# A change to a kernel

A Trainium2 kernel in raw Bass. Each change is traced through the code before it is run; then its result is given, and at the end why.

## The inputs

From the reference program:

~~~python
D_MODEL = 1024
BATCH = 1
SEQ = 512
DEPTH = 1
HEAD_DIM = 64
HEADS_PER_GROUP = 4
DILATED_GROUPS = ((128, 1), (512, 4), (2048, 16))
N_GROUPS = len(DILATED_GROUPS)
N_ATTN_HEADS = N_GROUPS * HEADS_PER_GROUP
ATTN_WIDTH = N_ATTN_HEADS * HEAD_DIM
ATTN_OUT_WIDTH = HEADS_PER_GROUP * HEAD_DIM
ROT_DIM = HEAD_DIM // 4
ROPE_THETA = 500000.0
BLOCK = 128
POOL_WINDOWS = (2, 4, 8, 16)
POOL_GROUP_WIDTH = 128
POOL_WIDTH = len(POOL_WINDOWS) * POOL_GROUP_WIDTH
N_BRANCHES = 2
IN_WIDTH = 3 * ATTN_WIDTH + POOL_WIDTH + N_BRANCHES * D_MODEL
D_FF = 2816
RMS_EPS = 1e-6
DEPTH_2 = 2
CHUNK = 64
N_MIXERS = 2
N_HEADS = 16
HEAD_DIM_2 = D_MODEL // N_HEADS
IDX_HEADS = 8
IDX_DIM = 64
TOPK_MAX = 256
Q_BLOCK = 128
ROPE_THETA_2 = 10000.0
SSM_GROUP = 16
N_GROUPS_2 = D_MODEL // SSM_GROUP
SSM_STATE = 64
CONV_W = 3
EPS = 1e-6
NEG = -1e30
N_ATTN = (DEPTH_2 + 1) // 2
N_SSM = DEPTH_2 // 2
IN_COLS = 3 * D_MODEL + IDX_HEADS * IDX_DIM + IDX_DIM + IDX_HEADS
def setup_inputs(seed=0):
    out = dict(first_inputs(seed))
    for name, value in second_inputs(seed + 1).items():
        if name != "x":
            out[name + "_2"] = value
    return out
def setup_inputs(seed=0):
    import zlib
    import numpy as np
    out = dict(_drawn_inputs(seed))
    spreads = {}
    factors = {'ffn1_norm': 5.332,
     'mix_norm': 5.013,
     'pool_scale': 5.573,
     'ffn2_norm': 6.749,
     'norm_mix_2': 8.0,
     'norm_ffn_2': 6.393,
     'attn_q_gain_2': 8.0,
     'attn_k_gain_2': 8.0,
     'ssm_a_re_2': 64.0,
     'ssm_a_im_2': 35.64,
     'ssm_log_dt_2': 43.32,
     'ssm_b_re_2': 46.888,
     'ssm_b_im_2': 48.896,
     'ssm_c_re_2': 46.64,
     'ssm_c_im_2': 51.92,
     'ffn_conv_b_2': 6.872}
    for name, (base, spread) in spreads.items():
        noise = np.random.default_rng([zlib.crc32(name.encode()), seed]).standard_normal(out[name].shape)
        drawn = base * np.exp(spread * noise) if base else spread * noise
        out[name] = __import__('jax').numpy.asarray(drawn.astype(out[name].dtype))
    for name, factor in factors.items():
        out[name] = (out[name] * factor).astype(out[name].dtype)
    return out
~~~

## The kernel

This version passes the check below. Parts that the changes do not touch are left out, as marked.

~~~python
from contextlib import ExitStack
import numpy as np
import concourse.bass as bass
from concourse import mybir
F32 = mybir.dt.float32
I32 = mybir.dt.int32
ALU = mybir.AluOpType
ACT = mybir.ActivationFunctionType
AX = mybir.AxisListType
P = 128
T = 512
D = 1024
KC = D // P
F = 2816
FC = F // P
NB = T // P
EPS = 1e-6
RING = 4
WCOL = 256
# ... lines 20 to 22 left out
NP = FC // 2
HALF = T // 2
HD = 64
# ... lines 26 to 42 left out
def shape_constants():
# ... lines 44 to 71 left out
    first = band & (kj >= P)
# ... lines 73 to 101 left out
VROWS = {}
VTILES = 6
def vector_rows():
    at = 0
# ... lines 106 to 108 left out
        VROWS[name] = at
# ... lines 110 to 116 left out
def vector_columns(inputs):
# ... lines 118 to 127 left out
    for name in ("attn_q_gain_2", "attn_k_gain_2"):
        gain = np.asarray(inputs[name]).reshape(2, HD // 2)
# ... lines 130 to 139 left out
INNER = ((2, 3, 4), (2, 3, 4), (2, 3), (2, 3))
# ... lines 141 to 186 left out
NORM_OF_FFN = (0, 2, 5, 7)
# ... lines 188 to 252 left out
UNITS = attention_units()
def build(nc, a, out, stop=None):
    ctx = ExitStack()
    with ctx:
        def sb(name, shape, dt=F32):
            return ctx.enter_context(nc.sbuf_tensor(name, shape, dt))
        def sem(name):
            return ctx.enter_context(nc.semaphore(name))
        xT = sb("xT", [P, KC, T])
        hT = sb("hT", [P, KC, T])
        ring = sb("ring", [P, RING, SLOT])
        const = sb("const", [P, NCONST])
        vcol = sb("vcol", [P, VTILES, P])
        mod = sb("mod", [P, 96])
        modg = sb("modg", [P, 32])
        poolw = sb("poolw", [P, 4, P])
# ... lines 269 to 275 stand in the diff
        extra = sb("extra", [P, 3 * P])
        ps = ctx.enter_context(nc.psum_tensor("ps", [P, 8, T], F32))
        def C(name, rows=P):
            lo, hi = CONST[name]
            return const[0:rows, lo:hi]
        def vec(name, k):
            row = VROWS[name] + k
            if name == "ffn_conv_w_2":
# ... lines 284 to 290 stand in the diff
            def __init__(self, start=0):
                self.at = start
            def take(self, n):
                self.at += n
                assert self.at <= 24576, self.at
                return phase[:, self.at - n:self.at]
        gT = phase[:, 0:FC * T]
        cond_row = phase[:, 20480:20480 + D]
        ada_slab = [phase[:, 21504 + j * D:21504 + (j + 1) * D] for j in range(3)]
        u2 = sb("u2", [P, 2, HALF])
        hx = phase[:, FC * T:FC * T + 3 * (KC // 2) * HALF].rearrange("p (s c t) -> p s c t", s=3, c=KC // 2)
        quadrants = [act_t[:, 2 * w:2 * w + 2, :].rearrange("p j t -> p (j t)") for w in range(2)]
        convolved = [[sq[:, 0, :], sq[:, 1, :]], [acc[:, :], rs[:, :]]]
# ... lines 304 to 310 left out
        def inner_pieces(k):
            flat = [phase[:, FC * T - 4 * P:FC * T], poolw[:, :, :].rearrange("p g d -> p (g d)"), masks[:, 0:12 * P]]
            if k < 2:
                flat += [sq[:, :, :].rearrange("p j t -> p (j t)"), acc[:, :], rs[:, :]]
            else:
                flat += [phase[:, RING_TOP:RING_TOP + 16 * P]]
            return [x[:, at:at + 2 * P].rearrange("p (c x) -> p c x", c=2) for x in flat
                    for at in range(0, x.shape[1], 2 * P)]
# ... lines 319 to 327 left out
        def gx(r, s):
            at = FC * T + 3 * (KC // 2) * HALF + 3 * HALF * r if r < 8 else FC * T + 3 * HALF * (r - 8)
            return phase[:, at + HALF * s:at + HALF * (s + 1)]
# ... lines 331 to 360 left out
        w_loaded = [sem(f"w_loaded{i}") for i in range(RING)]
        tile_done = sem("tile_done")
        x_ready = sem("x_ready")
        sq_ready = sem("sq_ready")
        sq_added = sem("sq_added")
        sum_done = sem("sum_done")
        root_done = sem("root_done")
        rinv_done = sem("rinv_done")
        spread_done = sem("spread_done")
        sq2_ready = sem("sq2_ready")
        sq2_added = sem("sq2_added")
        gains2_done = sem("gains2_done")
# ... lines 373 to 430 left out
        def load_slot(sp, n, src, dst_cols=None):
            if n >= RING:
                sp.wait_ge(tile_done, FREES[n - RING])
            _, c, w = src.shape
            dst = ring[:, n % RING, 0:c * w].rearrange("p (c w) -> p c w", c=c)
            sp.dma_start(dst, src).then_inc(w_loaded[n % RING], 16)
# ... lines 437 to 443 left out
        def strassen_loads(sp, k, wa, wb, wd, b_off, after_first=None, before_down=None):
            n0 = SLOT0[f"ffn{k}"]
            wa, wb, wd = feat(wa), feat(wb), feat(wd)
            for b in range(NP):
                load_slot(sp, n0 + 2 * b, wa[:, :, b * WCOL:(b + 1) * WCOL])
                load_slot(sp, n0 + 2 * b + 1, wb[:, :, b_off + b * WCOL:b_off + (b + 1) * WCOL])
                if b == 1 and after_first is not None:
# ... lines 451 to 459 left out
        def wtile(n, c, chunks, lo, hi):
            width = {KC: WCOL, FC // 2: WCOL}[chunks]
# ... lines 462 to 464 left out
        def down_pe(pe, k, after_half=None):
            n0, e0 = SLOT0[f"ffn{k}"], TILE0[f"ffn{k}"]
            norm, p0 = NORM_OF_FFN[k], FC * k
            nd = n0 + FC
            for q in range(4):
                for s in range(2):
                    slot_wait(pe, nd + 2 * q + s)
                    for t in range(2):
                        m = 2 * q + t
                        if s == 0 and q >= 2:
                            pe.wait_ge(x_ready, KC * norm + m - 3)
# ... lines 476 to 596 left out
        def strassen_up_pe(pe, k):
            n0, e0 = SLOT0[f"ffn{k}"], TILE0[f"ffn{k}"]
            norm, h0 = NORM_OF_FFN[k], h_before(NORM_OF_FFN[k])
# ... lines 600 to 603 left out
            def inner(p, w, name):
# ... lines 605 to 617 left out
                if p == 1 and name in ("P5", "P6", "P7", "P4"):
                    if w == 4:
                        pe.wait_ge(last_mixed, 4 * k + ("P5", "P6", "P4", "P7").index(name) + 1)
                    else:
                        pe.wait_ge(in_mixed, 8 * k + 2 * ("P5", "P6", "P7", "P4").index(name) + 2)
# ... lines 623 to 672 left out
        def strassen_down_pe(pe, k, between=None):
# ... lines 674 to 678 left out
            for q in range(KC // 2):
                bank_of = {name: 4 * (q % 2) + b for name, b in
                           (("P1", 0), ("P2", 0), ("P6", 1), ("P7", 2), ("P4", 2), ("P5", 3), ("P3", 3))}
                for half, names in enumerate((("P1", "P6", "P7", "P5"), ("P2", "P4", "P3"))):
                    for g, (lo, hi) in enumerate(GROUPS):
                        n, last = n0 + 3 * q + g, hi == NP
# ... lines 685 to 727 left out
        def first_step(dve, k, w, step):
# ... lines 729 to 741 left out
            else:
                dst, b = ((c21, bank + 2), (c12, bank + 3))[step - 4]
                ins = dve.tensor_tensor(dst, u, ps[:, b, 0:HALF], ALU.add)
            ins.then_inc(quad, 1)
        def pair_step(dve, k, p, step):
# ... lines 747 to 757 left out
            def add(dst, x, y):
                dve.tensor_tensor(dst, x, y, ALU.add).then_inc(quad, 1)
# ... lines 760 to 842 left out
        def g_mix_last_dve(dve, k):
            last = (4, "P3") if 4 in INNER[k] else (1, "P4")
            dve.wait_ge(tile_done, TILE0[f"ffn{k}"] + EVENTS[k][("up", NP - 1) + last])
# ... lines 846 to 850 left out
        def strassen_silu_act(act, k, after=lambda p: None):
            e0, p0 = TILE0[f"ffn{k}"], FC * k
            def first(p, w):
# ... lines 854 to 895 left out
        def strassen_silu_dve(dve, k, after=lambda p: None):
# ... lines 897 to 907 left out
            for p in range(NP):
# ... lines 909 to 920 left out
                else:
                    for step in range(1, 26):
# ... lines 923 to 925 left out
                        if step in SLAB_BEHIND:
                            ada_slab_dve(dve, k, 4 * p - 2 + SLAB_BEHIND.index(step))
# ... lines 928 to 934 left out
        def strassen_down_act(act, k, after=lambda q: None):
# ... lines 936 to 944 left out
        def strassen_residual_dve(dve, k, factor, add=None):
            e0 = TILE0[f"ffn{k}"]
            u, c22 = u2[:, 0, :], u2[:, 1, :]
            for q in range(KC // 2):
# ... lines 949 to 953 left out
                def quadrant(tile, t, x):
                    dst = xT[:, tile, t * HALF:(t + 1) * HALF]
                    return dve.scalar_tensor_tensor(dst, x, factor(tile), dst, ALU.mult, ALU.add)
# ... lines 957 to 959 left out
                one, two = 2 * q + 1, 2 * q
# ... lines 961 to 965 left out
                quadrant(two, 0, u).then_inc(quad, 1)
                quadrant(one, 1, u).then_inc(quad, 1)
# ... lines 968 to 977 left out
                quadrant(two, 1, c22).then_inc(quad, 1)
                slab(3)
                done("P2")
                quadrant(one, 0, ps[:, bank, 0:HALF]).then_inc(quad, 1)
                done("P4")
                quadrant(two, 0, ps[:, bank + 2, 0:HALF]).then_inc(x_ready, 1)
                if q and add is not None:
                    add(2 * q - 1)
                done("P3")
# ... lines 987 to 992 stand in the diff
            o = nth(n)
            if n:
                act.wait_ge(x_ready, KC * (n - 1) + m + 1)
# ... lines 996 to 1053 stand in the diff
            keep_warm(pe, NORM_BANK + 1, WARM[1])
            pe.wait_ge(rinv_done, RINV[nth(n)])
# ... lines 1056 to 1071 stand in the diff
            def to_order(x):
# ... lines 1073 to 1080 stand in the diff
            if o:
                dve.wait_ge(spread_done, SPREADS[o] - 1)
            spread_dve(dve, rs, "rinv").then_inc(rinv_done, 1)
            dve.wait_ge(spread_done, SPREADS[o])
            for c in range(KC):
                dve.scalar_tensor_tensor(to_order(hT[:, c, :]), from_natural(xT[:, c, :]), gain(c),
                                         from_natural(ps[:, NORM_BANK + 1, :]), ALU.mult, ALU.mult)\
                    .then_inc(signal, 1)
        def square_final(act, m):
            if m == 0:
                act.wait_ge(gated, 2 * FC)
            if m >= 2:
                act.wait_ge(sq2_added, m - 1)
            act.activation(sq2[:, m % 2, :], xT[:, m, :], ACT.Square, scale=vec("final_norm", m))\
                .then_inc(sq2_ready, 1)
        def add_square_final(dve, m):
            dve.wait_ge(sq2_ready, m + 1)
            if m == 0:
                dve.tensor_copy(acc2, sq2[:, 0, :]).then_inc(sq2_added, 1)
            else:
                dve.wait_ge(sq2_added, m)
# ... lines 1102 to 1119 stand in the diff
                at[0] += 1
# ... lines 1121 to 1142 stand in the diff
                                         ALU.mult, ALU.mult).then_inc(h_scaled, 1)
            dve.wait_ge(spread_done, 5)
# ... lines 1145 to 1151 stand in the diff
            for c in range(KC):
                act.wait_ge(h_scaled, first + c + 1)
                act.activation(hT[:, c, :], hT[:, c, :], ACT.Identity, bias=shift(c)).then_inc(h_ready, 1)
                if after is not None:
                    after(c)
        SLABS = 6 * KC
        def cond_load(act, l):
            act.dma_start(cond_row, a["c_2"].to_broadcast([P, D])).then_inc(cond_loaded, 16)
# ... lines 1160 to 1172 left out
        def ada_slab_dve(dve, l, s):
# ... lines 1174 to 1178 left out
            dve.tensor_tensor_reduce(slab, slab, cond, 1.0, vcol[:, 1, at:at + 1], ALU.mult, ALU.add,
                                     mod[:, at:at + 1]).then_inc(ada_step, 1)
        def ada_mod_dve(dve, l):
            dve.wait_ge(ada_step, SLABS * (l + 1))
            for part, name in ((1, "norm_mix_2"), (4, "norm_ffn_2")):
                row = VROWS[name] + KC * l
                dve.scalar_tensor_tensor(modg[:, KC * (2 * l + part // 4):KC * (2 * l + part // 4 + 1)],
                                         mod[:, (6 * l + part) * KC:(6 * l + part + 1) * KC], 1.0,
                                         vcol[:, 0, row:row + KC], ALU.add, ALU.mult).then_inc(mod_done, 1)
# ... lines 1188 to 1193 left out
        def out_combine_pool(pool, at, n, q, steps=range(4)):
# ... lines 1195 to 1210 left out
        def out_mix_dve(dve, at, c, b11, b12, b21, b22, t1, t2, t4, steps=range(4)):
# ... lines 1212 to 1222 left out
        def outputs_pe(pe, at, n0, x0, right, first):
            banks = {"P1": 0, "P2": 0, "P6": 1, "P7": 2, "P4": 2, "P5": 3, "P3": 3}
            for q in range(KC // 2):
                n, i = n0 + q, 28 * at + 7 * q
                for name in ("P1", "P6", "P7", "P5", "P2", "P4", "P3"):
# ... lines 1228 to 1244 left out
                    for c in range(KC // 2):
                        if q == 0 and name == "P1":
                            first(c)
                        elif q == 0:
                            pe.wait_ge(o_mixed, 4 * (KC // 2 * at + c + 1))
                        mm = pe.matmul(ps[:, out_bases(q) + banks[name], 0:HALF], left[:, c], right(name, c),
                                       start=(name in ("P1", "P6", "P7", "P5") and c == 0), stop=(c == KC // 2 - 1),
                                       skip_group_check=True)
# ... lines 1253 to 1264 left out
        def outputs_dve(dve, at, norm, e, factor):
            u, c22 = u2[:, 0, :], u2[:, 1, :]
            for q in range(KC // 2):
                bank, one, two = out_bases(q), 2 * q + 1, 2 * q
                def step(n):
                    return 28 * at + 7 * q + n
                def done(n):
                    dve.wait_ge(tile_done, e + 7 * q + n)
                def quadrant(tile, t, x):
                    dst = xT[:, tile, t * HALF:(t + 1) * HALF]
                    return dve.scalar_tensor_tensor(dst, x, factor(tile), dst, ALU.mult, ALU.add)
# ... lines 1276 to 1279 left out
                quadrant(two, 0, u).then_inc(o_quad, 1)
                quadrant(one, 1, u).then_inc(o_quad, 1)
# ... lines 1282 to 1287 left out
                quadrant(two, 1, c22).then_inc(o_quad, 1)
                done(5)
                quadrant(one, 0, ps[:, bank, 0:HALF]).then_inc(o_quad, 1)
                done(6)
# ... lines 1292 to 1300 stand in the diff
                to, of = part * 32, (part ^ 1) * 32
                act.activation(dst[to:to + 32], src[of:of + 32], ACT.Copy).then_inc(signal, 1)
        e1, n1 = TILE0["mix1"], SLOT0["mix1"]
        E_SLOTS, E_PZ, E_BR, E_OUT1 = 12, 110, 114, 130
# ... lines 1305 to 1328 left out
        def mix1_first_values(pe, c):
# ... lines 1330 to 1333 left out
            for i in range(NB):
# ... lines 1335 to 1340 left out
        def mix1_norm_pe(pe):
# ... lines 1342 to 1344 left out
            mix1_first_values(pe, 2)
            mix1_first_values(pe, 3)
            pe.wait_ge(rinv_done, RINV[1])
            pe.matmul(ps[:, NORM_BANK + 1, :], C("ones"), rs[:, :], start=True, stop=True).then_inc(spread_done, 1)
# ... lines 1349 to 1356 stand in the diff
            dve.wait_ge(spread_done, SPREADS[1] - 1)
            spread_dve(dve, rs, "rinv").then_inc(rinv_done, 1)
            dve.wait_ge(spread_done, SPREADS[1])
            for c in range(KC):
                if c < KC - 1:
                    dve.wait_ge(v_chunks, c + 1)
                else:
                    dve.wait_ge(tile_done, e1 + NB)
                dve.tensor_tensor(hT[:, c, :], hT[:, c, :], ps[:, NORM_BANK + 1, :], ALU.mult).then_inc(h_ready, 1)
        def mix1_pe(pe):
            def gemm(out, n, t, src, chunks=KC, first=None):
                for c in range(chunks):
                    if first is not None:
                        first(c)
                    mm = pe.matmul(out, wtile(n, c, KC, t * P, (t + 1) * P), src(c),
# ... lines 1372 to 1389 left out
            def part(s, name, banks):
# ... lines 1391 to 1405 left out
                for c in range(KC // 2):
                    mm = pe.matmul(ps[:, bank, 0:HALF], left[:, c], right[name](c),
                                   start=(name in ("P1", "P6", "P7", "P5") and c == 0), stop=(c == KC // 2 - 1),
                                   skip_group_check=True)
                mm.then_inc(tile_done, 1)
            for s in range(6):
                base = 4 if s % 2 == 0 else 0
                for name in PRODUCTS:
                    if s == 1 and name in ("P1", "P6", "P7", "P5"):
                        pe.wait_ge(evac1, 9 + PRODUCTS.index(name))
# ... lines 1416 to 1545 left out
        def mix1_act(act):
            act.wait_ge(rinv_done, RINV[1] - 1)
# ... lines 1548 to 1554 left out
            def first(s, bank):
# ... lines 1556 to 1575 left out
            for u in range(NU + 1):
# ... lines 1577 to 1583 left out
                if u < NU:
                    act.wait_ge(s_soft, 3 * u + 3)
                    act.activation(s1[:, u % 2, :], s1[:, u % 2, :], ACT.Exp, scale=HD ** -0.5).then_inc(s_exp, 1)
# ... lines 1587 to 1589 left out
                if u % 2 == 0 and g >= 1:
                    act.wait_ge(m_quad, 5 * (6 + g))
                    one, two = gates[2 * g - 2], gates[2 * g - 1]
                    act.activation(one[:, HALF:], one[:, HALF:], ACT.Exp, scale=-1.0).then_inc(m_gexp, 1)
                    act.activation(two, two, ACT.Exp, scale=-1.0).then_inc(m_gexp, 1)
                if u % 2 == 0 and u < NU:
                    first(6 + g, 0)
                if u % 2 == 1:
                    act.wait_ge(tile_done, e1 + E_SLOTS + 7 * (6 + g) + 5)
                    act.activation(gates[2 * g][:, 0:HALF], ps[:, 0, 0:HALF], ACT.Exp, scale=-1.0).then_inc(m_gexp, 1)
            act.wait_ge(s_strow, 1)
            for k in range(6):
                dst, src = rows[k], ps[0:HPG, 2 + k, :]
                if k >= 2:
                    dst, src = by_residue(dst), natural(src)
                act.activation(dst, src, ACT.Copy).then_inc(s_stc, 1)
            for g in range(G1):
                act.wait_ge(s_w, 3 + g)
                act.activation(rows[2 * g], rows[2 * g], ACT.Exp, scale=HD ** -0.5).then_inc(s_wexp, 1)
# ... lines 1609 to 1611 left out
            for g in range(4):
                act.wait_ge(s_py, g + 1)
                act.activation(hT[:, g, :], ps[:, g % 2, :], ACT.Identity, scale=vec("pool_scale", g)).then_inc(s_pyc, 1)
        def mix1_dve(dve):
# ... lines 1616 to 1676 left out
            def soft(u):
                s, m, _, mask, b = parts(u)
# ... lines 1679 to 1685 left out
                dve.tensor_reduce(m, s, AX.X, ALU.max).then_inc(s_soft, 1)
                dve.wait_ge(s_soft, 3 * u + 2)
                dve.tensor_tensor(s, s, m.unsqueeze(2).to_broadcast([P, b, T // b]), ALU.subtract).then_inc(s_soft, 1)
            def total(u):
                s, _, l, _, _ = parts(u)
                dve.wait_ge(s_exp, u + 1)
                dve.tensor_reduce(l, s, AX.X, ALU.add).then_inc(s_sum, 1)
            def gate(u):
# ... lines 1694 to 1696 left out
                dve.reciprocal(gates[u], gates[u]).then_inc(s_gate, 1)
            for u in range(NU + 2):
# ... lines 1699 to 1707 left out
                if u >= 2 and (u == NU + 1 or (UNITS[u - 2][0], UNITS[u - 2][1] // 2) !=
                               (UNITS[u - 1][0], UNITS[u - 1][1] // 2)):
                    g, h, _ = UNITS[u - 2]
                    o = 3 * (h // 2) + g
                    dve.wait_ge(s_pv, u - 1)
                    dst, src = og1[:, o, :], ps[:, 2 + o % 2, :]
                    if g:
                        dst, src = by_residue(dst), natural(src)
                    dve.tensor_copy(dst, src).then_inc(s_og, 1)
                if u < NU:
                    one, two = gates[u // 2 * 2], gates[u // 2 * 2 + 1]
# ... lines 1719 to 1738 left out
            dve.reciprocal(tot, tot).then_inc(s_w, 1)
# ... lines 1740 to 1754 left out
            for m in range(KC):
# ... lines 1756 to 1758 left out
                dve.tensor_tensor(act_t[:, m % 2, :], ps[:, m % 2, :], gates[KC + m], ALU.mult).then_inc(s_merge, 1)
# ... lines 1760 to 1775 left out
        def mix1_pool(pool):
# ... lines 1777 to 1794 left out
            for g, win in enumerate(POOLS):
                pool.wait_ge(evac1, C_PZ + g + 1)
                cur, lag, k = pool_x[g], 1, 0
                while lag < win:
                    dst = pool_s[k % 2]
# ... lines 1800 to 1804 left out
                mean = pool_s[k % 2]
                pool.tensor_scalar(mean[:, PAD:], cur[:, PAD:], 1.0 / win, 0.0, ALU.mult, ALU.add).then_inc(s_pool, 1)
# ... lines 1807 to 1850 left out
        def tables_act(act):
            act.wait_ge(s_ang, 8)
            act.activation(C("sin"), C("cos"), ACT.Sin, scale=C("half_sign")).then_inc(s_sin, 1)
            act.activation(C("cos"), C("cos"), ACT.Abs).then_inc(s_sin, 1)
            act.wait_ge(s_sin, 2)
            act.activation(C("cos"), C("cos"), ACT.Sin, bias=C("half_pi"), scale=-1.0).then_inc(s_sin, 1)
# ... lines 1857 to 1931 left out
        def mix2_pe(pe):
# ... lines 1933 to 1940 left out
            for t in range(4):
                if t % 2 == 0:
                    slot_wait(pe, n2 + t // 2)
                gemm(ps[:, t, :], n2 + t // 2, t % 2, lambda c: hT[:, c, :],
                     first=(lambda c: pe.wait_ge(h_ready, hn + c + 1)) if t == 0 else None)
# ... lines 1946 to 2385 left out
        GC = 16
# ... lines 2387 to 2390 left out
        CA = [ca_flat[:, n * PAIRS * 5 * GC:(n + 1) * PAIRS * 5 * GC].rearrange("p (j i c) -> p j i c", j=PAIRS, i=5)
# ... lines 2392 to 2394 left out
        CT = [direct_flat[:, n * KC * P:(n + 1) * KC * P].rearrange("p (c s) -> p c s", c=KC) for n in range(2)]
        NPAR = 20
        par = r3.take(NPAR * PAIRS).rearrange("p (k j) -> p k j", k=NPAR)
        DECAY, TURNS = 0, 1
# ... lines 2399 to 2451 left out
        def ssm_loads(sp):
# ... lines 2453 to 2462 left out
            for n, name in enumerate(("ssm_b_re_2", "ssm_b_im_2")):
                src = a[name][0].rearrange("(u g j) s c -> g j s u c", g=2, j=2)
# ... lines 2465 to 2476 left out
        def ssm_place_direct(sp):
            sp.wait_ge(s_drow, 4)
            sp.wait_ge(s_zero, 1)
            for j in range(2):
                for u in range(2):
                    for g in range(2):
                        for l in range(STRIDE):
                            src = 32 * (2 * u + g) + GC * j
# ... lines 2485 to 2499 left out
            def step(ins):
                at[0] += 1
                ins.then_inc(s_small, 1)
                dve.wait_ge(s_small, at[0])
# ... lines 2504 to 2555 left out
        def ssm_narrow(eng, n, signal):
            eng.wait_ge(s_parc, 7)
            src = CT[n].rearrange("p c (v j x) -> p c v j x", v=4, j=2)
            dst = CA[n].rearrange("p (c v) i x -> p c v i x", v=4)
# ... lines 2560 to 2609 left out
        def ssm_turned_act(act, step):
            act.wait_ge(s_par, step + 1)
            if step == 0:
                for n in range(2):
                    for b in range(2):
                        act.activation(CT[n][:, 4 * b:4 * b + 4, :],
                                       ps[:, 4 + 2 * n + b, :].rearrange("p (c s) -> p c s", c=4), ACT.Copy,
                                       scale=1.0 - 2.0 * n).then_inc(s_parc, 1)
            elif step == 1:
                both = ps[:, 4:7, :].rearrange("p b (k x) -> p (b k) x", x=HD)
# ... lines 2620 to 2661 left out
        def ssm_skip_dve(dve):
            dve.tensor_reduce(own_row, C("ident").rearrange("p (b x) -> p x b", x=GC), AX.X, ALU.add).then_inc(s_drow, 1)
            dve.wait_ge(s_drow, 1)
            gain = vcol[:, VROWS["ssm_d_2"] // P, VROWS["ssm_d_2"] % P:VROWS["ssm_d_2"] % P + KC]
            dve.tensor_copy(skip_rows, gain.unsqueeze(2).to_broadcast([P, KC, GC])).then_inc(s_drow, 1)
# ... lines 2667 to 2751 left out
        def ssm_pe(pe):
# ... lines 2753 to 2774 left out
            for c in range(SSM_UNITS + 2):
# ... lines 2776 to 2801 left out
                if c >= 2:
# ... lines 2803 to 2805 left out
                    for n in range(3):
                        for t, half, cols in each():
                            mm = pe.matmul(ps[half, y_bank(v), cols], CA[n // 2][half, 4 * v + t, 1:5, :],
                                           state[v % 2][half, n, t, :], start=False, stop=(n == 2),
                                           skip_group_check=True)
# ... lines 2811 to 2814 left out
            def product(b, w, name):
# ... lines 2816 to 2840 left out
                for c in range(KC // 2):
                    if b == 1 and w == 0 and name in MIXED_OF:
                        pe.wait_ge(o_mixed, 4 * (2 * (KC // 2) + c) + MIXED_OF[name])
                    mm = pe.matmul(ps[:, bank, 0:HALF], left[:, c], glu_right(name, c),
                                   start=(name in ("P1", "P6", "P7", "P5") and c == 0), stop=(c == KC // 2 - 1),
                                   skip_group_check=True)
# ... lines 2847 to 2859 left out
        def nearest(act, u):
# ... lines 2861 to 2863 left out
            for j in range(4):
                act.activation(frac[:, b, j * NK:(j + 1) * NK], steps, ACT.Copy,
                               scale=par[:, TURNS, 4 * u + j:4 * u + j + 1]).then_inc(s_near, 1)
            act.wait_ge(s_near, 6 * u + 4)
            act.activation(near[:, b, :], frac[:, b, :], ACT.Identity, bias=C("magic")[:, 0:1]).then_inc(s_near, 1)
            act.wait_ge(s_near, 6 * u + 5)
            act.activation(near[:, b, :], near[:, b, :], ACT.Identity, bias=C("magic")[:, 1:2]).then_inc(s_near, 1)
        def table(act, u):
# ... lines 2872 to 2876 left out
            act.activation(sinT[u % 3], frac[:, b, :], ACT.Sin, scale=TURN).then_inc(s_tab, 1)
            act.activation(near[:, b, :], frac[:, b, :], ACT.Abs).then_inc(s_tab, 1)
            act.wait_ge(s_tab, 3 * u + 2)
            act.activation(cosT[u % 3], near[:, b, :], ACT.Sin, bias=C("half_pi"), scale=-TURN).then_inc(s_tab, 1)
# ... lines 2881 to 2889 left out
        def ssm_act(act):
# ... lines 2891 to 2906 left out
            def first(b, w):
# ... lines 2908 to 2932 left out
        def ssm_dve(dve):
# ... lines 2934 to 2981 left out
            def quad_step(b, w, step):
# ... lines 2983 to 2994 left out
                else:
                    dst, bank_at = ((c21, bank + 2), (c12, bank + 3))[step - 4]
# ... lines 2997 to 3044 left out
                pool.tensor_scalar(x[:, j * NK:(j + 1) * NK], C("ones"), par[:, DECAY, 4 * u + j:4 * u + j + 1], 0.0,
                                   ALU.mult, ALU.add).then_inc(s_decay, 1)
# ... lines 3047 to 3088 left out
        def out_stores(sp):
            for m in range(KC):
                sp.wait_ge(x_ready, 7 * KC + m + 1)
                sp.dma_start(out[m * P:(m + 1) * P, :], xT[:, m, :]).then_inc(s_out, 16)
            sp.wait_ge(s_out, 16 * KC)
        def positions_load(sp):
            sp.wait_ge(sum_done, 3)
# ... lines 3096 to 3101 left out
        def on(stage):
            return stop is None or stage <= stop
        @block.sync
        def _(sp):
            for m in range(0, KC, 2):
                sp.dma_start(xT[:, m:m + 2, :], feat(a["x"])[:, m:m + 2, :]).then_inc(s_x[m // 2], 16)
            sp.dma_start(const[:, 0:FIRST_CONST], a["shape_constants"][:, 0:FIRST_CONST]).then_inc(s_const, 16)
            sp.dma_start(vcol[:, :, :], a["vectors"]).then_inc(s_vcol, 16)
# ... lines 3110 to 3125 left out
                strassen_loads(sp, 3, up[1], up[1], a["ffn_w_down_2"][1], F)
            if stop is None:
                out_stores(sp)
            if stop is not None:
                sp.wait_ge(x_ready, KC * {0: 1, 1: 2, 2: 3, 3: 5, 4: 6, 5: 7}[stop])
        @block.tensor
        def _(pe):
            pe.wait_ge(s_const, 16)
            norm_pe(pe, 0)
            strassen_up_pe(pe, 0)
            strassen_down_pe(pe, 0)
            mix1_norm_pe(pe)
            if on(1):
                pe.wait_ge(s_late, 32)
# ... lines 3140 to 3160 left out
        def _(act):
# ... lines 3162 to 3165 left out
            def square_and_gain(q):
                for m in range(2 * q, 2 * q + 2):
                    square(act, 1, m)
                    act.activation(hT[:, m, :], xT[:, m, :], ACT.Copy, scale=vec("mix_norm", m)).then_inc(h_scaled, 1)
# ... lines 3170 to 3178 left out
                outputs_act(act, 0, e1 + E_OUT1, lambda m: square(act, 2, m))
                norm_act(act, 2)
            if on(2):
                strassen_silu_act(act, 1, lambda p: tables_act(act) if p == 8 else None)
# ... lines 3183 to 3189 stand in the diff
                shift_act(act, 4, KC, lambda c: shift_of(0, 0, c))
                mix2_act(act)
                outputs_act(act, 1, e2 + E2_OUT, lambda m: square(act, 5, m))
                norm_act(act, 5)
# ... lines 3194 to 3212 left out
                norm_act(act, 7)
                shift_act(act, 7, 4 * KC, lambda c: shift_of(1, 3, c))
            if on(6):
                strassen_conv_act(act, 3)
                strassen_down_act(act, 3)
        @block.vector
        def _(dve):
# ... lines 3220 to 3225 stand in the diff
            strassen_residual_dve(dve, 0, lambda m: 0.5, lambda m: add_square(dve, 1, m))
            mix1_norm_dve(dve)
            if on(1):
                dve.wait_ge(s_late, 32)
                mix1_dve(dve)
                norm_dve(dve, 2, lambda c: vec("ffn2_norm", c))
            if on(2):
# ... lines 3233 to 3240 stand in the diff
                mix2_dve(dve)
                norm_dve(dve, 5, lambda c: modg[:, KC + c:KC + c + 1], shifted=True)
            if on(4):
                h_mix_dve(dve, 2)
# ... lines 3245 to 3257 left out
        def _(pool):
# ... lines 3259 to 3277 left out
def kernel(**inputs):
# ... lines 3279 to 3284 left out
    for name in INPUTS + list(laid_out):
# ... lines 3286 to 3292 left out
        args[name] = nc.dram_tensor(f"in_{name}", x.shape, mybir.dt.from_np(x.dtype), kind="ExternalInput").ap()
    out = nc.dram_tensor("out", (D, T), F32, kind="ExternalOutput").ap()
# ... lines 3295 to 3297 left out
~~~

## The check

Each version is built for the chip and then run in the instruction-level simulator with its race detector on. The run must end, and the outputs must be finite and agree with the reference within bounds. A version can fail by a data race, a semaphore race, a deadlock, NaN or inf, wrong values, a read of memory that it has not written, or a refusal by the build. The simulator fills memory that was never written with NaN and refuses most reads of bytes that still belong to an earlier tile. The race detector takes semaphore waits and drains, with what follows from them, as order. Queue order serves between TensorE's matmuls and transposes, except in the row-tile case below; on another engine it does not order a compute instruction's write after an earlier compute instruction's read, whatever the distance. It also counts as data races, when nothing orders them, two engines on one PSUM bank and 32-partition quadrant, reads included; two matmuls from different row tiles of one tiling mode into one bank and quadrant; and two Pool instructions in which different Q7 cores both read or both write the same 16 partitions, the cores being counted from each operand's start partition. A wait on an engine's compute instruction covers its earlier compute instructions. Most reads of SBUF or PSUM bytes last written under another tensor's name are refused, padding included.

## Change 1, to the kernel above

~~~diff
--- before.py
+++ after.py
@@ -269,7 +269,7 @@
         acc = sb("acc", [P, T])
         sq = sb("sq", [P, 2, T])
         rs = sb("rs", [P, T])
-        norm_small = sb("norm_small", [P, 6 * NB])
+        norm_small = sb("norm_small", [P, 7 * NB])
         gains2 = sb("gains2", [P, KC])
         act_t = sb("act_t", [P, 4, T])
         phase = sb("phase", [P, 24576])
@@ -284,7 +284,7 @@
                 row = VROWS[name] + P * (k // CONV_ROWS) + k % CONV_ROWS
             return vcol[:, row // P, row % P:row % P + 1]
         def small(name):
-            k = ("mean", "root", "rinv", "mean2", "root2", "rinv2").index(name)
+            k = ("both", "root", "rinv", "final_columns", "root2", "rinv2").index(name)
             return norm_small[:, k * NB:(k + 1) * NB]
         sq2, acc2 = act_t[:, 0:2, :], act_t[:, 2, :]
         class Region:
@@ -987,6 +987,8 @@
                 quadrant(one, 1, ps[:, bank + 3, 0:HALF]).then_inc(x_ready, 1)
                 if add is not None:
                     add(2 * q)
+        SUMMED = [KC - 1, KC - 1, KC - 1, KC - 2, KC - 1, KC - 1, KC - 1]
+        ADDED = [sum(SUMMED[:o]) for o in range(8)]
         def nth(n):
             return n if n < 4 else n - 1
         def square(act, n, m):
@@ -996,58 +998,66 @@
             else:
                 act.wait_ge(s_x[m // 2], 16)
             if m >= 2:
-                act.wait_ge(sq_added, (KC - 1) * o + m - 1)
+                act.wait_ge(sq_added, ADDED[o] + m - 1)
             elif o:
-                act.wait_ge(*((sq_added, (KC - 1) * o) if m == 0 else (sum_done, o)))
+                act.wait_ge(sum_done, o)
             act.activation(sq[:, m % 2, :], xT[:, m, :], ACT.Square).then_inc(sq_ready, 1)
         def add_square(dve, n, m):
-            if m == KC - 1:
+            if m >= SUMMED[nth(n)]:
                 return
             o = nth(n)
             dve.wait_ge(sq_ready, KC * o + m + 1)
             if m == 0:
                 if o:
                     dve.wait_ge(sum_done, o)
-                    dve.wait_ge(sq_added, (KC - 1) * o)
+                    dve.wait_ge(sq_added, ADDED[o])
                 dve.tensor_copy(acc[:, :], sq[:, 0, :]).then_inc(sq_added, 1)
             else:
-                dve.wait_ge(sq_added, (KC - 1) * o + m)
+                dve.wait_ge(sq_added, ADDED[o] + m)
                 dve.tensor_tensor(acc[:, :], acc[:, :], sq[:, m % 2, :], ALU.add).then_inc(sq_added, 1)
         def residual_dve(dve, n, tile, bank_of, factor, after=None, squares=True):
             for m in range(KC):
+                if m == KC - 1 and squares:
+                    add_square(dve, n, m - 1)
                 dve.wait_ge(tile_done, tile + m + 1)
                 dve.scalar_tensor_tensor(xT[:, m, :], ps[:, bank_of(m), :], factor(m), xT[:, m, :],
                                          ALU.mult, ALU.add).then_inc(x_ready, 1)
-                if m >= 1 and squares:
+                if 1 <= m < KC - 1 and squares:
                     add_square(dve, n, m - 1)
                 if after is not None and m in after:
                     after[m]()
             if squares:
                 add_square(dve, n, KC - 1)
         WARM_COLS = 128
-        WARM = (0, 3, 3, 1)
+        WARM = (1, 5, 3, 1)
         NORM_BANK = 4
-        def sum_columns(pe, src, at):
+        def sum_columns(pe, src, at, first, last, step=1, moving=None):
+            moving = C("ones")[:, 0:1] if moving is None else moving
+            width = moving.shape[-1]
             for i in range(NB):
-                mm = pe.matmul(ps[:, NORM_BANK, at + i:at + i + 1], src[:, i * P:(i + 1) * P], C("ones")[:, 0:1],
-                               start=True, stop=True)
+                mm = pe.matmul(ps[:, NORM_BANK, at + step * i:at + step * i + width], src[:, i * P:(i + 1) * P], moving,
+                               start=first, stop=last, skip_group_check=True)
             return mm
         def keep_warm(pe, bank, count):
             for _ in range(count):
                 pe.matmul(ps[:, bank, P:P + WARM_COLS], C("ones"), const[:, 0:WARM_COLS], start=True, stop=True)
         def norm_sums_pe(pe, n):
             o = nth(n)
-            pe.wait_ge(sq_added, (KC - 1) * (o + 1))
-            sum_columns(pe, acc, 0)
+            pe.wait_ge(sq_added, ADDED[o + 1])
             if n == 3:
-                pe.wait_ge(sq2_added, KC - 1)
-                sum_columns(pe, acc2, 2 * NB)
-            keep_warm(pe, NORM_BANK, WARM[0])
-            pe.wait_ge(sq_ready, KC * (o + 1))
-            mm = sum_columns(pe, sq[:, (KC - 1) % 2, :], NB)
-            if n == 3:
-                pe.wait_ge(sq2_ready, KC)
-                mm = sum_columns(pe, sq2[:, (KC - 1) % 2, :], 3 * NB)
+                columns = small("final_columns")
+                sum_columns(pe, acc, 0, True, False, step=2)
+                pe.wait_ge(sq2_added, KC - 2)
+                sum_columns(pe, acc2, 1, True, False, step=2)
+                pe.wait_ge(sq_ready, KC * o + KC - 1)
+                sum_columns(pe, sq[:, (KC - 2) % 2, :], 0, False, False, step=2, moving=columns[:, 0:2])
+                pe.wait_ge(sq_ready, KC * (o + 1))
+                mm = sum_columns(pe, sq[:, (KC - 1) % 2, :], 0, False, True, step=2, moving=columns[:, 2:4])
+            else:
+                sum_columns(pe, acc, 0, True, False)
+                keep_warm(pe, NORM_BANK, WARM[0])
+                pe.wait_ge(sq_ready, KC * (o + 1))
+                mm = sum_columns(pe, sq[:, (KC - 1) % 2, :], 0, False, True)
             mm.then_inc(sum_done, 1)
         def norm_pe(pe, n):
             norm_sums_pe(pe, n)
@@ -1056,16 +1066,13 @@
             pe.matmul(ps[:, NORM_BANK + 1, :], C("ones"), rs[:, :], start=True, stop=True).then_inc(spread_done, 1)
             keep_warm(pe, NORM_BANK, WARM[2] if n in (5, 6, 7) else WARM[3])
         def norm_act(act, n):
-            act.wait_ge(rinv_done, RINV[nth(n)] - 2)
-            act.activation(small("root"), small("mean"), ACT.Sqrt, bias=C("eps"), scale=1.0 / D)\
+            act.wait_ge(sum_done, nth(n) + 1)
+            act.activation(small("root"), ps[:, NORM_BANK, 0:NB], ACT.Sqrt, bias=C("eps"), scale=1.0 / D)\
                 .then_inc(root_done, 1)
         def spread_dve(dve, dst, x):
             return dve.tensor_tensor(dst[:, :].rearrange("p (i t) -> p i t", i=NB),
                                      C("ident").unsqueeze(1).to_broadcast([P, NB, P]),
                                      small(x).unsqueeze(2).to_broadcast([P, NB, P]), ALU.mult)
-        def total_dve(dve, dst, at):
-            return dve.tensor_reduce(small(dst), ps[:, NORM_BANK, at:at + 2 * NB].rearrange("p (s i) -> p i s", s=2),
-                                     mybir.AxisListType.X, ALU.add)
         def norm_dve(dve, n, gain, shifted=False, by_residue_of_4=False):
             def from_natural(x):
                 return x.rearrange("p (k r) -> p r k", r=STRIDE) if by_residue_of_4 else x
@@ -1073,8 +1080,6 @@
                 return x.rearrange("p (r k) -> p r k", r=STRIDE) if by_residue_of_4 else x
             signal = h_scaled if shifted else h_ready
             o, r = nth(n), RINV[nth(n)]
-            dve.wait_ge(sum_done, o + 1)
-            total_dve(dve, "mean", 0).then_inc(rinv_done, 1)
             dve.wait_ge(root_done, ROOTS[o])
             dve.reciprocal(small("rinv"), small("root")).then_inc(rinv_done, 1)
             dve.wait_ge(rinv_done, r - 1)
@@ -1102,18 +1107,24 @@
                 dve.tensor_tensor(acc2, acc2, sq2[:, m % 2, :], ALU.add).then_inc(sq2_added, 1)
         def norms_pe(pe):
             norm_sums_pe(pe, 3)
-            keep_warm(pe, NORM_BANK + 1, 2 * WARM[1])
-            pe.wait_ge(rinv_done, RINV[3] - 1)
+            keep_warm(pe, NORM_BANK + 1, 7)
+            pe.wait_ge(rinv_done, RINV[3] - 2)
             pe.matmul(ps[:, NORM_BANK + 1, :], C("ones"), rs[:, :], start=True, stop=True).then_inc(spread_done, 1)
             pe.wait_ge(rinv_done, RINV[3])
             pe.matmul(ps[:, NORM_BANK + 3, :], C("ones"), acc[:, :], start=True, stop=True).then_inc(spread_done, 1)
+        def final_columns_dve(dve):
+            row = VROWS["final_norm"] + KC - 2
+            gain, columns = vcol[:, row // P, row % P:row % P + 2], small("final_columns")
+            dve.tensor_copy(columns, C("ones")[:, 0:NB]).then_inc(gains2_done, 1)
+            dve.wait_ge(gains2_done, 1)
+            dve.tensor_tensor(columns.rearrange("p (c s) -> p s c", s=2)[:, 1], gain, gain, ALU.mult)\
+                .then_inc(gains2_done, 1)
         def norms_act(act):
+            act.wait_ge(sum_done, 4)
+            sums = ps[:, NORM_BANK, 0:2 * NB].rearrange("p (i s) -> p s i", s=2)
+            act.activation(small("root"), sums[:, 0], ACT.Sqrt, bias=C("eps"), scale=1.0 / D).then_inc(root_done, 1)
             act.wait_ge(rinv_done, RINV[2] + 2)
-            act.activation(small("root"), small("mean"), ACT.Sqrt, bias=C("eps"), scale=1.0 / D)\
-                .then_inc(root_done, 1)
-            act.wait_ge(rinv_done, RINV[2] + 5)
-            act.activation(small("root2"), small("mean2"), ACT.Sqrt, bias=C("eps"), scale=1.0 / D)\
-                .then_inc(root_done, 1)
+            act.activation(small("root2"), small("both"), ACT.Sqrt, scale=1.0 / D).then_inc(root_done, 1)
         def norms_dve(dve):
             at = [RINV[2]]
             def step(ins):
@@ -1121,22 +1132,18 @@
                 ins.then_inc(rinv_done, 1)
                 dve.wait_ge(rinv_done, at[0])
             dve.wait_ge(sum_done, 4)
-            total_dve(dve, "mean2", 2 * NB).then_inc(rinv_done, 1)
-            total_dve(dve, "mean", 0).then_inc(rinv_done, 1)
-            at[0] += 2
-            dve.wait_ge(root_done, 4)
-            step(dve.reciprocal(small("rinv"), small("root")))
-            step(dve.tensor_tensor(small("mean2"), small("mean2"), small("rinv"), ALU.mult))
-            step(dve.tensor_tensor(small("mean2"), small("mean2"), small("rinv"), ALU.mult))
+            sums = ps[:, NORM_BANK, 0:2 * NB].rearrange("p (i s) -> p s i", s=2)
+            step(dve.tensor_scalar(small("both"), sums[:, 0], EPS, EPS * EPS * D, ALU.mult, ALU.add))
+            step(dve.tensor_tensor(small("both"), small("both"), sums[:, 1], ALU.add))
             dve.tensor_tensor(gains2[:, :], vcol[:, VROWS["final_norm"] // P, VROWS["final_norm"] % P:][:, 0:KC],
                               modg[:, 0:KC], ALU.mult).then_inc(gains2_done, 1)
             dve.wait_ge(root_done, 5)
             step(dve.reciprocal(small("rinv2"), small("root2")))
-            step(dve.tensor_tensor(small("rinv2"), small("rinv2"), small("rinv"), ALU.mult))
             step(spread_dve(dve, rs, "rinv2"))
+            step(dve.reciprocal(small("rinv"), small("root")))
             step(spread_dve(dve, acc, "rinv"))
             assert at[0] == RINV[3]
-            dve.wait_ge(gains2_done, 1)
+            dve.wait_ge(gains2_done, 3)
             dve.wait_ge(spread_done, 4)
             for c in range(KC):
                 dve.scalar_tensor_tensor(hT[:, c, :], xT[:, c, :], gains2[:, c:c + 1], ps[:, NORM_BANK + 1, :],
@@ -1145,7 +1152,7 @@
             for c in range(KC):
                 dve.scalar_tensor_tensor(xT[:, c, :], xT[:, c, :], vec("final_norm", c), ps[:, NORM_BANK + 3, :],
                                          ALU.mult, ALU.mult).then_inc(x_ready, 1)
-        RINV = [3, 6, 9, 18, 21, 24, 27]
+        RINV = [2, 4, 6, 12, 14, 16, 18]
         ROOTS = [1, 2, 3, 5, 6, 7, 8]
         SPREADS = [1, 2, 3, 5, 6, 7, 8]
         def shift_act(act, n, first, shift, after=None):
@@ -1292,9 +1299,12 @@
                 quadrant(two, 0, ps[:, bank + 2, 0:HALF]).then_inc(x_ready, 1)
                 if q:
                     add_square(dve, norm, 2 * q - 1)
+                if one == KC - 1:
+                    add_square(dve, norm, two)
                 done(7)
                 quadrant(one, 1, ps[:, bank + 3, 0:HALF]).then_inc(x_ready, 1)
-                add_square(dve, norm, 2 * q)
+                if one < KC - 1:
+                    add_square(dve, norm, two)
             add_square(dve, norm, KC - 1)
         def swap_halves_act(act, dst, src, signal):
             for part in range(4):
@@ -1349,8 +1359,6 @@
             for c in range(4, KC):
                 mix1_first_values(pe, c)
         def mix1_norm_dve(dve):
-            dve.wait_ge(sum_done, 2)
-            total_dve(dve, "mean", 0).then_inc(rinv_done, 1)
             dve.wait_ge(root_done, ROOTS[1])
             dve.reciprocal(small("rinv"), small("root")).then_inc(rinv_done, 1)
             dve.wait_ge(rinv_done, RINV[1] - 1)
@@ -3183,7 +3191,8 @@
                 def squares(q):
                     for m in range(2 * q, 2 * q + 2):
                         square(act, 3, m)
-                        square_final(act, m)
+                        if m < KC - 2:
+                            square_final(act, m)
                 strassen_down_act(act, 1, squares)
             if on(3):
                 norms_act(act)
@@ -3220,6 +3229,7 @@
             for m in range(KC):
                 add_square(dve, 0, m)
             dve.wait_ge(s_vcol, 16)
+            final_columns_dve(dve)
             norm_dve(dve, 0, lambda c: vec("ffn1_norm", c))
             h_mix_dve(dve, 0)
             strassen_silu_dve(dve, 0)
@@ -3233,8 +3243,9 @@
                 h_mix_dve(dve, 1)
                 strassen_silu_dve(dve, 1, lambda p: tables_dve(dve, p))
                 def add_both(m):
-                    add_square(dve, 3, m)
-                    add_square_final(dve, m)
+                    if m < KC - 2:
+                        add_square(dve, 3, m)
+                        add_square_final(dve, m)
                 strassen_residual_dve(dve, 1, lambda m: 0.5, add_both)
             if on(3):
                 norms_dve(dve)
~~~

### Trace

1. Hunks, in the diff's order.
 - `norm_small` grows to 7*NB. Its slots become both, root, rinv, final_columns, root2 and rinv2.
 - `SUMMED` and `ADDED` replace the (KC-1)*o counts on `sq_added`. `square` for m<2 now waits `sum_done`.
 - `residual_dve` moves one add earlier.
 - `WARM` changes. `sum_columns` gains start/stop flags, a step and a moving operand. `norm_sums_pe` accumulates in PSUM bank 4.
 - `norm_act` waits `sum_done` and reads bank 4. `total_dve` is removed.
 - `norms_pe`, `norms_act` and `norms_dve` are rewritten, and `final_columns_dve` is new on `gains2_done`.
 - `RINV` becomes [2,4,6,12,14,16,18].
 - `outputs_dve` moves one add. `mix1_norm_dve` loses its reduce.
 - `squares` and `add_both` skip chunks 6 and 7 for the final sums. The Vector block calls `final_columns_dve`.

2. Space: the growth is 4 fp32, or 16 bytes per partition. The slots use k = 0..5, so columns 0..23 of 28. In bounds.

3. Counts. SUMMED = [7,7,7,6,7,7,7], so ADDED = [0,7,14,21,27,34,41,48].
 - For n=3, o=3: adds m=0..5 give `sq_added` 22..27, and PE waits ADDED[4]=27.
 - `square` m=7 waits 21+6=27, which is reachable. m=6 waits 26, by which time slot 0 of chunk 4 has been read.
 - For n=5, o=4: m=0 waits `sum_done` 4, and that signal follows the PE reads of both sq slots. Nothing is overwritten early.
 - The final sums have m=0..5, so `sq2_added` reaches 6 = KC-2.

4. RINV: an ordinary norm now has reciprocal and spread, two increments. Norm 3 has tensor_scalar (7), add (8), reciprocal rinv2 (9), spread rs (10), reciprocal rinv (11), spread acc (12). The assertion `at[0] == RINV[3]` holds at 12. PE waits 10 for rs and 12 for acc, and `norms_act` waits 8 for `both`. `gains2_done` counts 2 in `final_columns_dve` and 1 in `norms_dve`, so the wait for 3 is met. No deadlock here.

5. Algebra of norm 3. The even columns hold S1 and the odd columns S2. `both` = EPS*S1 + EPS²*D + S2, divided by D under the root. That is m2 + eps*(m1+eps), which equals the old rinv2*rinv. `columns` = (1, g6², 1, g7²), and moving 0:2 for chunk 6 and 2:4 for chunk 7 fits. The formula is right if the sums are.

6. Are the bytes read by `final_columns_dve` ready? It does `dve.tensor_copy(columns, C("ones")[:, 0:NB])`. `C` is a slice of `const`, loaded by `sp.dma_start(const[:, 0:FIRST_CONST]...).then_inc(s_const, 16)`.
 - The waits ahead of it in the Vector block are `sq_ready` in `add_square(dve, 0, m)`, the block's own `sq_added`, and `dve.wait_ge(s_vcol, 16)`. The block's opening lines stand in the diff and show no `s_const` wait.
 - `square` on ACT waits only `s_x[m // 2]` at n=0. The ACT block's opening lines are left out, so an `s_const` wait there cannot be excluded, but no printed line gives one.
 - `s_vcol` belongs to a later DMA on the same queue. The Trainium skill's DMA page says completion is not FIFO per issuing engine.
 - Before the change, the first constant read by this engine (ident in `spread_dve`) came after `sum_done`, which PE raised after `s_const`. The new read sits before any such wait. On the printed lines no `s_const` wait orders it against the DMA write.

7. Ordinary sums: does the second group accumulate? `sum_columns(pe, acc, 0, True, False)` issues i=0..3 with start=True into columns 0,1,2,3 of bank 4.
 - The Trainium skill's PSUM page says `first_mm` clears the written bits of the whole 2 KiB bank on the quadrants written. After i=3 only column 3's bit is set.
 - `keep_warm(pe, NORM_BANK, WARM[0])`, with WARM[0]=1, then writes columns 128..255 of bank 4 with start=True and clears column 3 too.
 - The `sq` matmuls with start=False find all four bits clear and overwrite. The sum holds only chunk 7, about an eighth of the total, so rinv is about sqrt(8) too large. Wrong values at norm 0 already, with no error.

8. Norm 3: after acc (0,2,4,6) and acc2 (1,3,5,7), all with start=True, only column 7's bit is set. Chunk 6 overwrites columns 0..6 and adds in 7; chunk 7 then adds. The same loss in seven columns of eight.

9. Bank 4 readers in norm 3. `norms_act`: `act.wait_ge(sum_done, 4)`, then Sqrt from `ps[:, NORM_BANK, 0:2*NB]`. `norms_dve`: `dve.wait_ge(sum_done, 4)`, then tensor_scalar from the same bank and all four quadrants, and the next step reads `sums[:, 1]`.
 - Is either ordered after the other? ACT's first activation waits on nothing of this DVE block. DVE waits `root_done` 5 only after both PSUM reads, and no wait on root_done 4 remains.
 - Two engines therefore read one bank and quadrant unordered, started by the same increment. The check counts reads. The old code had ACT read SBUF `mean` instead.

10. Remaining places. In `norm_act`, the later PE write into bank 4 (`keep_warm` at the end of `norm_pe`) follows `rinv_done`, hence `root_done`. `columns` is read by PE after `sq_added` increments that DVE issues later than its writes, so that is covered. The tensor_tensor at step 8 has one PSUM input, which is legal.

11. Weighing. Two unordered pairs stand: the early read of `ones` against its DMA, and the ACT/DVE reads of bank 4, the latter closed by no printed line on any schedule. The lost accumulation is also certain, but shows only when outputs are compared, after the detector has seen the accesses. The forecast is a data race first, with wrong values behind it.

Verdict before the run: it fails with a data race (chance of passing: 4 in 100).

### Result

The version failed with a data race.

~~~text
PsumBankConflict: PSUM bank conflict (core 0): Activation READ(ps) and the earlier DVE READ(ps) both use PSUM bank 4, partitions 0-31, and nothing orders them: the earlier instruction is DVE instruction #1330 and engine Activation is only synchronized with DVE instructions through #1329.
Prior Instruction I-15523 : DVE TensorScalarPtr wait:S[sum_done]>=4 out=[dt.float32@norm_small_set:[[28, 128], [1, 4]]] in=[dt.float32@ps_set+2048:[[4096, 128], [2, 4]], 0.000001, 0.000000001024] op0=AluOpType.mult reverse0=False op1=AluOpType.add reverse1=False apply_transpose=False is_tensor_scalar_addr=False is_scalar_tensor_tensor=False is_tensor_tensor_scan=False negate_second_output=False  update:S[rinv_done]++1
Current Instruction I-11214 : ACT Activation wait:S[sum_done]>=4 out=[dt.float32@norm_small_set+4:[[28, 128], [1, 4]]] in=[dt.float32@ps_set+2048:[[4096, 128], [2, 4]], dt.float32@const_set+256:[[3144, 128], [1, 1]], 0.0009765625, 0] func=ActivationFunctionType.Sqrt  update:S[root_done]++1
  Fil
~~~

## Trying a fix

Step 9: DVE #1330, the `tensor_scalar` into `both`, meets ACT I-11214, the `root` Sqrt, in bank 4; ACT is synchronized only through #1329. A repair must put that Sqrt behind both DVE reads. Steps 7 and 8 would follow, so each column's accumulation must finish before another start.

~~~diff
--- before.py
+++ after.py
@@ -1032,10 +1032,10 @@
         WARM = (1, 5, 3, 1)
         NORM_BANK = 4
-        def sum_columns(pe, src, at, first, last, step=1, moving=None):
-            moving = C("ones")[:, 0:1] if moving is None else moving
-            width = moving.shape[-1]
+        def sum_columns(pe, parts, step=1):
             for i in range(NB):
-                mm = pe.matmul(ps[:, NORM_BANK, at + step * i:at + step * i + width], src[:, i * P:(i + 1) * P], moving,
-                               start=first, stop=last, skip_group_check=True)
+                for j, (src, at, moving) in enumerate(parts):
+                    lo = at + step * i
+                    mm = pe.matmul(ps[:, NORM_BANK, lo:lo + moving.shape[-1]], src[:, i * P:(i + 1) * P], moving,
+                                   start=(j == 0), stop=(j == len(parts) - 1), skip_group_check=True)
             return mm
         def keep_warm(pe, bank, count):
@@ -1045,18 +1045,15 @@
             o = nth(n)
             pe.wait_ge(sq_added, ADDED[o + 1])
+            one = C("ones")[:, 0:1]
             if n == 3:
                 columns = small("final_columns")
-                sum_columns(pe, acc, 0, True, False, step=2)
                 pe.wait_ge(sq2_added, KC - 2)
-                sum_columns(pe, acc2, 1, True, False, step=2)
-                pe.wait_ge(sq_ready, KC * o + KC - 1)
-                sum_columns(pe, sq[:, (KC - 2) % 2, :], 0, False, False, step=2, moving=columns[:, 0:2])
                 pe.wait_ge(sq_ready, KC * (o + 1))
-                mm = sum_columns(pe, sq[:, (KC - 1) % 2, :], 0, False, True, step=2, moving=columns[:, 2:4])
+                mm = sum_columns(pe, [(sq[:, (KC - 2) % 2, :], 0, columns[:, 0:2]), (acc, 0, one), (acc2, 1, one),
+                                      (sq[:, (KC - 1) % 2, :], 0, columns[:, 2:4])], step=2)
             else:
-                sum_columns(pe, acc, 0, True, False)
                 keep_warm(pe, NORM_BANK, WARM[0])
                 pe.wait_ge(sq_ready, KC * (o + 1))
-                mm = sum_columns(pe, sq[:, (KC - 1) % 2, :], 0, False, True)
+                mm = sum_columns(pe, [(acc, 0, one), (sq[:, (KC - 1) % 2, :], 0, one)])
             mm.then_inc(sum_done, 1)
         def norm_pe(pe, n):
@@ -1123,6 +1120,6 @@
             act.wait_ge(sum_done, 4)
             sums = ps[:, NORM_BANK, 0:2 * NB].rearrange("p (i s) -> p s i", s=2)
+            act.wait_ge(rinv_done, RINV[2] + 2)
             act.activation(small("root"), sums[:, 0], ACT.Sqrt, bias=C("eps"), scale=1.0 / D).then_inc(root_done, 1)
-            act.wait_ge(rinv_done, RINV[2] + 2)
             act.activation(small("root2"), small("both"), ACT.Sqrt, scale=1.0 / D).then_inc(root_done, 1)
         def norms_dve(dve):
~~~

ACT now waits for `rinv_done` 8, after both DVE reads of bank 4; DVE needs nothing from ACT before that count, so no cycle forms. Each column, or pair in norm 3, gets its start and every addend before the next start clears written bits, and warming precedes them. The semaphore totals and space are unchanged. A later unordered bank access in left-out code remains possible, and the summing order may shift rounding slightly. A pass is likely. Chance of passing: 82 in 100.

The patched version passed the check.

The run confirms that the conflict on bank 4 is gone and that the outputs, with the sums regrouped, agree with the reference within the check's bounds; the patched version was not run on a chip. "A repair must put that Sqrt behind both DVE reads" is too strict: a DVE wait for `root_done` 4 before its first read of the bank would order the pair as well. "DVE needs nothing from ACT" is too wide: `sum_done` 4 rests on ACT's squares, though no cycle forms. The patch cures the race. It gives up `root`'s overlap with DVE's reads and the early `acc` sums. No run tested the regrouping alone.

## Why change 1 failed

The deciding rule, in the check and on the Trainium skill's PSUM page alike, is that two engines on one bank and 32-partition quadrant need an order, reads included. In the kernel before the change ACT read `small("mean")` in SBUF, after `rinv_done` at RINV[2] + 2 = 11, so `total_dve` alone read the sums in PSUM.

A chip run was not made. The PSUM page measures overlapping ScalarE and VectorE reads as `PSUM_COLLISION`, with mostly wrong data. These two reads start on the same increment, so a collision is possible, but they take only four elements per partition, and the page reports less wrong data for smaller footprints.

The trace in hindsight. The forecast before the run was right about the data race, and step 9 decided it. Step 11 is false in "Two unordered pairs stand": the printed lines establish one. For the `ones` pair step 6 admitted that ACT lines are left out. The message does not name it, and the patched version keeps that read and passes, so for the checker it is ordered. Two slips decided nothing. Step 5 leaves out a reciprocal root: one over the root of m2 + eps*(m1+eps) is what equals the old rinv2*rinv. Step 6 says that `square` waits only on `s_x` at n=0, but from m=2 on it also waits on `sq_added`.

The lost accumulation of steps 7 and 8 recounts correctly from the PSUM page's rule, but no run reported it: the first run stopped at the race, and the patched version finishes each group before the next start in the bank.

To carry over. When a change makes an engine access a PSUM bank that another engine also uses, as here by a direct read instead of an SBUF copy, check that its access is ordered against every other engine's access to that bank and quadrant, reads against reads included; a shared wait on the producer's semaphore gives no such order.
